# A change to a kernel

A Trainium2 kernel in raw Bass. Each change is traced through the code before it is run; then its result is given, and at the end why.

## The inputs

From the reference program:

~~~python
D_MODEL = 1024
BATCH = 1
SEQ = 256
DEPTH = 2
MEM_LEN = 256
N_EVEN = (DEPTH + 1) // 2
N_ODD = DEPTH // 2
D_FF = 2816
NORM_EPS = 1e-6
ATTN_BLOCK = 128
RET_HEADS = 4
RET_DK = 128
RET_DV = 128
RET_CHUNK = 128
RET_ROPE_BASE = 10000.0
SSM_HEADS = 8
SSM_HEAD_DIM = 64
SSM_D_INNER = SSM_HEADS * SSM_HEAD_DIM
SSM_D_STATE = 64
SSM_GROUPS = 2
SSM_CONV = 4
SSM_CHUNK = 128
SSM_CONV_DIM = SSM_D_INNER + 2 * SSM_GROUPS * SSM_D_STATE
EVEN_SPLITS = (RET_HEADS * RET_DK, RET_HEADS * RET_DK, RET_HEADS * RET_DV, RET_HEADS * RET_DV, SSM_D_INNER, SSM_CONV_DIM, SSM_HEADS)
EVEN_IN = sum(EVEN_SPLITS)
EVEN_MIX = RET_HEADS * RET_DV + SSM_D_INNER
NSA_HEADS = 8
NSA_KV_HEADS = 2
NSA_HEAD_DIM = 64
NSA_CMP_BLOCK = 32
NSA_CMP_STRIDE = 16
NSA_CMP_HIDDEN = 256
NSA_SEL_BLOCK = 64
NSA_TOPN = 16
NSA_WINDOW = 512
NSA_SEL_QBLOCK = 64
NSA_FORCE_SCORE = 1e6
SWA_HEADS = 8
SWA_KV_HEADS = 2
SWA_HEAD_DIM = 64
SWA_WINDOW = 128
ODD_IN = sum(ODD_SPLITS)
XATTN_HEADS = 4
~~~

The reference program's inputs, by name, type and shape:

~~~text
x: float32 [1, 256, 1024]
mem: float32 [1, 256, 1024]
norm_w: float32 [2, 4, 1024]
final_norm_w: float32 [1024]
mem_norm_w: float32 [1024]
ffn_w_gate: float32 [2, 2, 1024, 2816]
ffn_w_up: float32 [2, 2, 1024, 2816]
ffn_w_down: float32 [2, 2, 2816, 1024]
xattn_wq: float32 [2, 1024, 1024]
xattn_wkv: float32 [2, 1024, 2048]
xattn_wo: float32 [2, 1024, 1024]
even_w_in: float32 [1, 1024, 3336]
even_w_out: float32 [1, 1024, 1024]
ssm_conv_w: float32 [1, 4, 768]
ssm_conv_b: float32 [1, 768]
ssm_dt_bias: float32 [1, 8]
ssm_a_log: float32 [1, 8]
ssm_d: float32 [1, 8]
ssm_norm_w: float32 [1, 512]
odd_w_in: float32 [1, 1024, 2072]
odd_w_out: float32 [1, 1024, 1024]
nsa_cmp_pe: float32 [1, 2, 32, 64]
nsa_cmp_w1: float32 [1, 2, 2048, 256]
nsa_cmp_w2: float32 [1, 2, 256, 64]
swa_sinks: float32 [1, 8]
~~~

## The kernel

This version passes the check below. Parts that the changes do not touch are left out, as marked.

~~~python
from contextlib import ExitStack
import numpy as np
import concourse.bass as bass
from concourse import mybir
F32 = mybir.dt.float32
F32R = mybir.dt.float32r
BF16 = mybir.dt.bfloat16
ALU = mybir.AluOpType
ACT = mybir.ActivationFunctionType
AX = mybir.AxisListType
P = 128
SEQ, MEM, D = 256, 256, 1024
# ... lines 13 to 17 left out
CHUNK = KT * CW
EPS = 1e-6
RING = 3
WARM = 13
BIG = 1e30
RET_H, DK = 4, 128
# ... lines 24 to 29 left out
CMP_PAIRS = CMP_BLK // 2
# ... lines 31 to 41 left out
def shape_constants():
# ... lines 43 to 58 left out
    scale = DK ** -0.5
    put("decayT", np.where(diff[:, None, :] >= 0,
                           np.exp(np.maximum(diff, 0)[:, None, :] * log_g[None, :, None]), 0.0) * scale)
    put("zeta", np.exp((P - 1 - i)[:, None] * log_g[None, :]) * scale)
# ... lines 63 to 118 left out
def build(nc, d, out):
    at, n_chunks = chunk_plan()
    ctx = ExitStack()
    with ctx:
        def sb(name, shape, dt=F32):
            return ctx.enter_context(nc.sbuf_tensor(name, shape, dt))
        def LINES(n):
            return -(-n // 32) * 32
        def sem(name):
            return ctx.enter_context(nc.semaphore(name))
        ps = ctx.enter_context(nc.psum_tensor("ps", [P, 8, 512], F32))
        x = sb("x", [P, TT, D])
        xn = sb("xn", [P, TT, D])
        hT = sb("hT", [P, KT, 2, SEQ], F32R)
        hT_hi, hT_lo = hT[:, :, 0, :], hT[:, :, 1, :]
        XC_W = 2 * CMP_PAIRS * 64 + 64
        arena_r = sb("arena_r", [P, LINES(XC_W)], F32R)
        memT_hi = sb("memT_hi", [P, KT, MEM], F32R)
        memT_lo = sb("memT_lo", [P, KT, MEM], F32R)
        raw = sb("raw", [P, RING, CHUNK])
        w_hi = sb("w_hi", [P, RING, CHUNK], F32R)
        w_lo = sb("w_lo", [P, RING, CHUNK], F32R)
        xk = sb("xk", [P, KT, MEM])
        xv = sb("xv", [P, TT, D])
        DT_AT, GATE_AT, SMALL_W = 0, KT * SSM_H, KT * SSM_H + KT * 3 * NH + 120
        small_w = xk[:, :, :].rearrange("p k c -> p (k c)")[:, 1024:1024 + SMALL_W]
        ARENA = 11760
        consts = sb("consts", [P, LINES(CONST_W)])
        arena = sb("arena", [P, LINES(ARENA)])
        small_w_hi = sb("small_w_hi", [P, LINES(SMALL_W)], F32R)
# ... lines 149 to 155 stand in the diff
        half_rstd = sb("half_rstd", [P, 2])
        norm_cols = sb("norm_cols", [P, 9 * KT])
        rstd_mem = sb("rstd_mem", [P, 2])
        first_keys = sb("first_keys", [P, 2, MEM])
        mem_row = sb("mem_row", [P, MEM])
        conv_w = sb("conv_w", [P, CONV_W, XT])
        conv_b = sb("conv_b", [P, XT])
        head_rows = sb("head_rows", [P, 4, SSM_H])
        w2 = sb("w2", [P, 2, 2, HD])
        pe_pairs = sb("pe_pairs", [P, 2, CMP_PAIRS])
        ssm_nw = sb("ssm_nw", [P, SSM_IN])
        def part(at_, shape):
            size = int(np.prod(shape))
            assert at_ + size <= ARENA, (at_, shape)
            v = arena[:, at_:at_ + size]
# ... lines 171 to 188 left out
        norm_w = xk[:, 0:4, :].rearrange("p a b -> p (a b)")
        turned_raw = xn[:, :, :].rearrange("p t (a c) -> p (t a) c", c=SEQ)
        raw_in = [sem(f"raw_in{i}") for i in range(RING)]
        hi_done = sem("hi_done")
        lo_done = sem("lo_done")
        chunks_used = sem("chunks_used")
        small_in = sem("small_in")
        x_in = [sem(f"x_in{t}") for t in range(TT)]
        ident_in = sem("ident_in")
# ... lines 198 to 204 stand in the diff
        smalls_split = sem("smalls_split")
        neg_half_set = sem("neg_half_set")
        sq_done = sem("sq_done")
        rstd_done = sem("rstd_done")
        xn_done = sem("xn_done")
        transposed = sem("transposed")
        hT_hi_done = sem("hT_hi_done")
        hT_done = sem("hT_done")
        x_added = sem("x_added")
# ... lines 214 to 233 left out
        BLOCKS = [(0, 0), (0, 1), (1, 0), (1, 1)]
# ... lines 235 to 240 left out
        def sum_at(v, t):
            return 4 * (v % 2) + 2 * t
# ... lines 243 to 249 left out
        def pieces_of(name):
# ... lines 251 to 272 left out
            return [(("k", D), src[2 * P * i:2 * P * (i + 1), :].rearrange("(k p) c -> p k c", p=P))]
        order = sorted((v, k) for k, v in at.items() if k[0] != "ffn")
        named = {v: k for v, k in order}
        pieces = [len(pieces_of(named[n])) if n in named else 1 for n in range(n_chunks)]
        def landed(n):
            return 16 * sum(pieces[m] for m in range(n % RING, n + 1, RING))
        def parts_of(n):
            slot = n % RING
            return [(w_hi[:, slot, :], w_lo[:, slot, :], raw[:, slot, :])]
# ... lines 282 to 286 left out
        squares_out = part(3072, [TT, 2, 512])
# ... lines 288 to 392 left out
        def small_loads():
# ... lines 394 to 402 left out
            loads += [(head_rows[:, i, :], r.partition_broadcast(P)) for i, r in enumerate(rows)]
# ... lines 404 to 413 left out
        def _(sp):
            def load(n, dst_view, src):
                if n >= RING:
                    sp.wait_ge(lo_done, n - RING + 1)
                sp.dma_start(dst_view, src).then_inc(raw_in[n % RING], 16)
            def named_chunks(first, last):
                for n in range(first, last):
                    if n >= RING:
                        sp.wait_ge(lo_done, n - RING + 1)
                    for (kind, arg), src in pieces_of(named[n]):
                        sp.dma_start(slot_k(n, arg), src).then_inc(raw_in[n % RING], 16)
            def ffn(layer, which, first=False):
# ... lines 426 to 429 left out
                if first:
                    for kh in range(2):
                        ks = slice(4 * kh, 4 * kh + 4)
                        sp.dma_start(turned_raw[:, ks, :], d["xT"][:, ks, :]).then_inc(xT_in[kh], 16)
                        sp.dma_start(slot_k(base, CW)[:, ks, :], gate[0][:, ks, :])\
# ... lines 435 to 438 left out
                def turn(j):
                    for c, (w, width, row) in enumerate(((gate, CW, j + 1), (up, CW, j + 1), (down, D, j))):
                        n = base + 2 + c
                        if not (first and isinstance(j, int) and j == 0 and c == 0):
                            sp.wait_ge(lo_done, j * 3 + (n - RING + 1))
                        sp.dma_start(slot_k(n, width),
                                     w[bass.ds(row, 1)].rearrange("a p k c -> (a p) k c"))\
                          .then_inc(raw_in[n % RING], 16)
                        if first and isinstance(j, int) and j + c == 0:
                            for t in range(TT):
                                sp.dma_start(x[:, t, :], d["x"][0, t * P:(t + 1) * P, :]).then_inc(x_in[t], 16)
                if first:
                    turn(0)
                    turn(1)
                    sp.dma_start(mem_rows, d["mem"][0].rearrange("(t p) c -> p t c", p=P)).then_inc(mem_in, 16)
                    sp.wait_ge(start_done, KT)
                    sp.dma_start(turned_raw, d["memT"][:, :, :]).then_inc(memT_in, 16)
                    tables = small_loads()
                    for j in range(2, 6):
                        turn(j)
                        for dst, src in tables[3 * (j - 2):3 * (j - 1)]:
                            sp.dma_start(dst, src).then_inc(small_in, 16)
                    for j, (a, b) in ((6, (0, 4)), (7, (4, 7))):
                        turn(j)
                        with nc.allow_non_contiguous_dma(reason="a few KB of per-channel columns"):
                            for dst, src in strided_loads()[a:b]:
                                sp.dma_start(dst, src).then_inc(small_in, 16)
                with sp.Fori(8 if first else 0, FJ - 1) as j:
                    turn(j)
                n = base + FFN_CHUNKS - 1
                load(n, slot_k(n, D), down[FJ - 1])
            ffn(0, 0, first=True)
            named_chunks(at["ffn", 0, 0] + FFN_CHUNKS, at["ffn", 0, 1])
            ffn(0, 1)
            named_chunks(at["ffn", 0, 1] + FFN_CHUNKS, at["ffn", 1, 0])
# ... lines 474 to 483 stand in the diff
            made, steps = [0], [0]
            def step(ins):
                steps[0] += 1
                ins.then_inc(act_step, 1)
                act.wait_ge(act_step, steps[0])
            def hi_upto(limit):
                for n in range(made[0], min(limit, n_chunks)):
                    act.wait_ge(raw_in[n % RING], landed(n))
                    if n >= RING:
                        act.wait_ge(chunks_used, n - RING + 1)
                    for hi, _, src in parts_of(n):
                        ins = nc.scalar.activation(hi, src, ACT.Copy)
                    ins.then_inc(hi_done, 1)
                    made[0] = n + 1
            def squares(v, src, ready, tiles=(0, 1)):
                for t in tiles:
                    for h in range(2):
                        ready(t, h)
                        squared = squares_out[:, t, h, :] if v < 2 or v == 9 else xn[:, t, h * 512:(h + 1) * 512]
                        nc.scalar.activation(squared, src[:, t, h * 512:(h + 1) * 512], ACT.Square,
                                             scale=D ** -0.5, accum_out=msum[:, sum_at(v, t) + h:sum_at(v, t) + h + 1])\
                          .then_inc(sq_done, 1)
            def evac_hi(w, dst, tiles=(0, 1)):
                for t in tiles:
                    for kh in range(2):
                        act.wait_ge(transposed, 4 * w + 2 * t + kh + 1)
                        nc.scalar.activation(dst[:, 4 * kh:4 * kh + 4, t * P:(t + 1) * P],
                                             ps[:, 2 * t + kh, :].rearrange("p (k c) -> p k c", c=P),
                                             ACT.Copy).then_inc(hT_hi_done, 1)
            def weighted_hi(v, w, blocks):
                for t, kh in blocks:
                    act.wait_ge(transposed, 4 * w + 2 * t + kh + 1)
                    for k in range(4):
                        nc.scalar.activation(hT_hi[:, 4 * kh + k, t * P:(t + 1) * P],
                                             ps[:, 2 * t + kh, k * P:(k + 1) * P], ACT.Copy,
                                             scale=norm_col(v, 4 * kh + k)).then_inc(cols_hi_done, 1)
            def turned_hi(v, dst, ks, done):
                for k in ks:
                    nc.scalar.activation(dst[:, k, :], turned_raw[:, k, :], ACT.Copy,
                                         scale=norm_col(v, k)).then_inc(done, 1)
            def start():
# ... lines 525 to 530 left out
                nc.scalar.activation(w_hi[:, 0, CHUNK // 2:], raw[:, 0, CHUNK // 2:], ACT.Copy).then_inc(hi_done, 1)
                made[0] = 1
            def row_copy(v, bank):
                act.wait_ge(row_mm, nth(v) + 1)
                nc.scalar.activation(rstd_row, ps[:, bank, 0:SEQ], ACT.Copy).then_inc(row_read, 1)
            def norm(layer, i):
                v = norm_no(layer, i)
                def added(t, h):
                    act.wait_ge(x_added, 4 * (v - 2) + 2 * t + h + 1)
                for t in range(TT):
                    weighted_hi(v, SETS["norm", layer, i], BLOCKS[2 * t:2 * t + 2])
                    squares(v, x, added, tiles=(t,))
                if v == 2:
                    act.wait_ge(mem_row_mm, 1)
                    nc.scalar.activation(mem_row[:, :], ps[:, 5, 0:MEM], ACT.Copy).then_inc(mem_row_done, 1)
                if ("norm", layer, i) in FILL:
                    kv_chunk(*FILL["norm", layer, i])
            def kv_chunk(layer, i):
                if i >= 4:
                    act.wait_ge(chunks_used, at["kv", layer, i] + 1)
                    act.wait_ge(rstd_done, 4)
                    for t in range(TT):
                        ins = nc.scalar.activation(xv[:, t, (i - 4) * CW:(i - 3) * CW],
                                                   ps[:, KV_BANK[layer][i], t * CW:(t + 1) * CW], ACT.Copy,
                                                   scale=rstd_mem[:, t:t + 1])
                    ins.then_inc(v_read, 1)
                hi_upto(at["kv", layer, i] + 4)
            def ffn(layer, which):
                f, base = 2 * layer + which, at["ffn", layer, which]
                def gate_out(j, used):
                    act.wait_ge(chunks_used, used)
                    if not isinstance(j, int) or j + f:
                        act.wait_ge(gate_read, j + f * FJ)
                    nc.scalar.activation(gate_lo, ps[:, 0:2, SEQ:], ACT.Copy).then_inc(gate_copied, 1)
# ... lines 565 to 569 left out
                def up_out(j, used):
                    act.wait_ge(chunks_used, used)
                    if not isinstance(j, int) or j + f:
                        act.wait_ge(up_read, j + f * FJ)
                    nc.scalar.activation(up_lo, ps[:, 2:4, SEQ:], ACT.Copy).then_inc(up_copied, 1)
                def hidden(count, dst):
                    act.wait_ge(mult_done, count)
                    nc.scalar.activation(dst, gu.rearrange("p (k c) -> p k c", k=2),
                                         ACT.Copy).then_inc(gu_hi_done, 1)
                def turn(j, between=lambda c: None):
                    def split(m):
                        act.wait_ge(raw_in[m % RING], (j - 1) * 16 + landed(m))
                        act.wait_ge(chunks_used, (j - 1) * 3 + (m - RING + 1))
                        nc.scalar.activation(w_hi[:, m % RING, :], raw[:, m % RING, :], ACT.Copy).then_inc(hi_done, 1)
# ... lines 584 to 590 left out
                    act.wait_ge(chunks_used, j * 3 + (base + 2))
# ... lines 592 to 596 left out
                if f == 0:
                    squares(0, x, lambda t, h: act.wait_ge(x_in[t], 16))
# ... lines 599 to 606 left out
                if f == 0:
                    for j in range(1, 4):
                        turn(j)
                    turn(4, lambda c: c and squares(1, mem_rows, lambda t, h: act.wait_ge(mem_in, 16), tiles=(c - 1,)))
# ... lines 611 to 629 left out
            def cross(layer):
                u = 4 * layer
                wq, wo = at["wq", layer, 0], at["wo", layer, 0]
                def exponentials(h):
                    act.wait_ge(xs_["nmax"], u + h + 1)
                    for t in range(TT):
                        nc.scalar.activation(cr.p[:, h, t, :], ps[:, 4 + h, t * MEM:(t + 1) * MEM],
                                             ACT.Exp, bias=cr.nmax[:, 2 * h + t:2 * h + t + 1],
                                             accum_out=cr.rs[:, 2 * h + t:2 * h + t + 1]).then_inc(xs_["p_exp"], 1)
# ... lines 639 to 650 left out
                for h in range(XH):
                    act.wait_ge(xs_["pv_mm"], u + h + 1)
                    nc.scalar.activation(hT_hi[:, 2 * h:2 * h + 2, :],
                                         ps[:, h, :].rearrange("p (a c) -> p a c", a=2),
                                         ACT.Copy).then_inc(oT_hi_done, 1)
# ... lines 656 to 658 left out
            def probs_out(u, h):
                act.wait_ge(xs_["p_T"], u + h + 1)
                nc.scalar.activation(cr.pT[:, h, :, :], ps[:, (3, 1, 2, 3)[h], :].rearrange("p (a c) -> p a c", a=2),
                                     ACT.Copy).then_inc(xs_["pT_done"], 1)
            def even():
# ... lines 664 to 684 left out
                for t in range(TT):
                    act.wait_ge(es["xs_T"], t + 1)
                    nc.scalar.activation(ev.xh[:, t, :, :], ps[:, 4 + t, :].rearrange("p (h c) -> p h c", h=SSM_H),
                                         ACT.Copy).then_inc(es["xh_done"], 1)
                act.wait_ge(es["xs_T"], 3)
                nc.scalar.activation(ev.b_tok, ps[:, 3, 0:P], ACT.Copy).then_inc(es["xh_done"], 1)
                for i, e in enumerate((7, 8)):
                    act.wait_ge(chunks_used, E + e + 1)
# ... lines 693 to 701 left out
                for i, e in enumerate((9, 10)):
                    act.wait_ge(chunks_used, E + e + 1)
                    tokens_out(xn[:, :, i * CW:(i + 1) * CW], e % 3, ACT.Silu)
                    hi_upto(E + e + 4)
                for i, dst in enumerate((ev.qT, ev.kT)):
                    for t in range(TT):
                        act.wait_ge(es["qk_T"], 2 * i + t + 1)
                        nc.scalar.activation(dst[:, t, :, :], ps[:, 4 + 2 * i + t, :].rearrange("p (a c) -> p a c", a=4),
                                             ACT.Copy).then_inc(es["qkT_done"], 1)
                for i, e in enumerate((11, 12)):
                    act.wait_ge(chunks_used, E + e + 1)
# ... lines 713 to 715 left out
                nc.scalar.activation(ev.sT, ps[:, 6, :], ACT.Copy).then_inc(es["st_done"], 1)
                kv_chunk(0, 1)
                act.wait_ge(es["ret_kv_mm"], 1)
                nc.scalar.activation(ev.kv, ps[:, 6, :].rearrange("p (a c) -> p a c", a=4),
                                     ACT.Copy).then_inc(es["kvs_done"], 1)
                kv_chunk(0, 2)
                for t in range(TT):
                    act.wait_ge(es["y_ready"], t + 1)
                    nc.scalar.activation(ev.xdt[:, t, :, :], ev.xh[:, t, :, :], ACT.Square,
                                         accum_out=ev.ssr[:, t:t + 1]).then_inc(es["y_sq"], 1)
                act.wait_ge(es["o_read"], 1)
                act.wait_ge(es["y_read"], 1)
                nc.scalar.activation(ev.mt[:, :, 0:4, :], ev.o, ACT.Square).then_inc(es["o_sq"], 1)
# ... lines 729 to 734 left out
            def tokens_out(dst, bank, func):
                for t in range(TT):
                    ins = nc.scalar.activation(dst[:, t, :], ps[:, bank, t * CW:(t + 1) * CW], func,
                                               scale=rstd[:, t:t + 1])
# ... lines 739 to 743 left out
            def odd():
                def weights_read(b):
                    act.wait_ge(os_["pc_T"], b + 1)
                    nc.scalar.activation(od.pcT[0:N_CMP, 2 * b:2 * b + 2, :],
                                         ps[0:N_CMP, 7, :].rearrange("p (h c) -> p h c", h=2),
                                         ACT.Copy).then_inc(os_["pcT_done"], 1)
# ... lines 750 to 755 left out
                nc.scalar.activation(od.gT[0:3 * NH, :], ps[0:3 * NH, 3, 0:SEQ], ACT.Copy).then_inc(os_["gT_done"], 1)
                for c, name in enumerate(ODD_ORDER):
                    if c == 0:
                        act.wait_ge(chunks_used, at["odd", name] + 1)
                        row_copy(6, 6)
                    hi_upto(at["odd", name] + 4)
                    if c == 1:
                        act.wait_ge(os_["gate_T"], 1)
                        act.wait_ge(half_done, HALF_DONE[6])
                        for t in range(TT):
                            ins = nc.scalar.activation(od.gates[:, 24 * t:24 * t + 24],
                                                       ps[:, 3, SEQ + 24 * t:SEQ + 24 * t + 24], ACT.Exp,
                                                       scale=half_rstd[:, t:t + 1])
                        ins.then_inc(os_["gates_done"], 1)
                    if c == 3:
                        act.wait_ge(os_["xc_done"], 1)
                        nc.scalar.activation(od.xc_hi, od.xc.rearrange("p k i g n -> p (k i) (g n)"), ACT.Copy)\
                          .then_inc(os_["xc_hi_done"], 1)
                for kv, name in enumerate(("qs1", "a")):
# ... lines 775 to 779 left out
                    act.wait_ge(chunks_used, at["cmp", 2 * kv + 1] + 1)
                    nc.scalar.activation(od.hid_rows[0:32 + 2 * N_CMP, kv, :], ps[0:32 + 2 * N_CMP, 5 + kv, 0:2 * P],
                                         ACT.Copy).then_inc(os_["hr_done"], 1)
                act.wait_ge(os_["c2_mm"], 1)
                act.wait_ge(os_["zeros_set"], 1)
                for par in range(2):
                    hs = slice(64 * par, 64 * par + 64)
                    last = nc.scalar.activation(od.kcT[hs, :, par, :],
                                                ps[hs, 7, 0:2 * N_CMP].rearrange("p (g n) -> p g n", g=2), ACT.Copy)
# ... lines 789 to 794 left out
                nc.scalar.activation(od.vc[0:N_CMP, :, :], ps[0:N_CMP, 7, 64:192].rearrange("p (g c) -> p g c", g=2),
                                     ACT.Copy).then_inc(os_["c2_read"], 1)
# ... lines 797 to 799 left out
                for u in range(6):
# ... lines 801 to 804 left out
                    for b in range(2):
# ... lines 806 to 808 left out
                        nc.scalar.activation(od.pT[u % 2][:, b, :, :], ps[:, 4 + b, :].rearrange("p (h c) -> p h c", h=4),
                                             ACT.Copy).then_inc(os_["pT_act"], 1)
# ... lines 811 to 818 left out
                    if u in PV_AFTER:
                        r = PV_AFTER.index(u)
                        act.wait_ge(os_["pv_mm"], r + 1)
                        nc.scalar.activation(hT_hi[:, 2 * r:2 * r + 2, :],
                                             ps[:, PV_BANK[r], :].rearrange("p (a c) -> p a c", a=2),
                                             ACT.Copy).then_inc(oT_hi_done, 1)
            def unit_exp(u, t):
# ... lines 826 to 829 left out
                for h in range(4):
                    if t == 0:
                        dst, src = od.p0[i][:, h, :], ps[:, 0, h * P:(h + 1) * P]
                    else:
                        dst, src = od.p1[i][:, h, :], ps[:, 1 + h % 2, (h // 2) * SEQ:(h // 2 + 1) * SEQ]
                    c = 4 * t + h
                    ins = nc.scalar.activation(dst, src, ACT.Exp, bias=od.nmax[i][:, c:c + 1],
                                               accum_out=od.rs[i][:, c:c + 1])
# ... lines 838 to 840 left out
            def small_tables(c):
                if c == 0:
                    act.wait_ge(small_in, SMALL)
                    act.wait_ge(small_w_set, 1)
                    nc.scalar.activation(small_w_hi[:, 0:SMALL_W], small_w, ACT.Copy)
                elif c == 1:
                    nc.scalar.activation(masks[:, :], masks_f, ACT.Copy).then_inc(consts_made, 1)
# ... lines 848 to 850 left out
            nc.scalar.activation(half_rstd[:, :], neg_half[:, 0:2], ACT.Silu)
# ... lines 852 to 857 left out
            cross(0)
            norm(0, 3)
            ffn(0, 1)
            norm(1, 0)
            ffn(1, 0)
            norm(1, 1)
            odd()
            hi_upto(at["wq", 1, 0] + 1)
            norm(1, 2)
# ... lines 867 to 878 stand in the diff
            V = nc.vector
            def step(ins):
                steps[0] += 1
                ins.then_inc(dve_step, 1)
                dve.wait_ge(dve_step, steps[0])
            def lo_upto(limit):
                for n in range(made[0], min(limit, n_chunks)):
                    dve.wait_ge(hi_done, n + 1)
                    for hi, lo, src in parts_of(n):
                        ins = V.tensor_tensor(lo, src, hi.bitcast(F32), ALU.subtract)
# ... lines 889 to 903 stand in the diff
                    dve.wait_ge(cols_hi_done, 16 * (nth(v) - 1) + 4 * b + 4)
                    for k in range(4):
                        ks, ts = 4 * kh + k, slice(t * P, (t + 1) * P)
                        ins = V.scalar_tensor_tensor(hT_lo[:, ks, ts], ps[:, b, k * P:(k + 1) * P],
                                                     norm_col(v, ks), hT_hi[:, ks, ts].bitcast(F32),
                                                     ALU.mult, ALU.subtract)
                    ins.then_inc(hT_done, 1)
            def turned_lo(v, hi, lo, ks, hi_sem, done):
                for k in ks:
# ... lines 913 to 915 left out
            def start():
                turned_lo(0, hT_hi, hT_lo, range(4), start_hi, start_done)
                dve.wait_ge(first_in, 16)
                V.tensor_copy(w_hi[:, 0, 0:CHUNK // 2], raw[:, 0, 0:CHUNK // 2]).then_inc(first_half_done, 1)
                turned_lo(0, hT_hi, hT_lo, range(4, KT), start_hi, start_done)
                dve.wait_ge(first_half_done, 1)
            def k_out(layer, i):
                dve.wait_ge(chunks_used, at["kv", layer, i] + 1)
# ... lines 924 to 927 left out
            def evac_lo(w, hi, lo, tiles=(0, 1)):
                for t in tiles:
                    for kh in range(2):
                        dve.wait_ge(hT_hi_done, 2 * t + kh + 1)
                        ks, ts = slice(4 * kh, 4 * kh + 4), slice(t * P, (t + 1) * P)
                        V.tensor_tensor(lo[:, ks, ts], ps[:, 2 * t + kh, :].rearrange("p (k c) -> p k c", c=P),
                                        hi[:, ks, ts].bitcast(F32), ALU.subtract).then_inc(hT_done, 1)
            def oT_lo(count, k0, bank):
                dve.wait_ge(oT_hi_done, count)
                V.tensor_tensor(hT_lo[:, k0:k0 + 2, :], ps[:, bank, :].rearrange("p (a c) -> p a c", a=2),
                                hT_hi[:, k0:k0 + 2, :].bitcast(F32), ALU.subtract).then_inc(oT_done, 1)
            def add_residual(last_chunk, coef, norm=None):
                r[0] += 1
                lo_upto(last_chunk + 2)
                for t in range(TT):
# ... lines 943 to 948 stand in the diff
                        by = coef if isinstance(coef, float) else coef[:, t:t + 1]
                        V.scalar_tensor_tensor(xs, ps[:, 4 + 2 * t + h, :], by, xs,
                                               ALU.mult, ALU.add).then_inc(x_added, 1)
                        if norm and (t, h) in ((0, 1), (1, 1)):
                            weighted_lo(norm_no(norm[1], norm[2]), SETS[norm],
                                        [(0, 0)] if t == 0 else [(0, 1), (1, 0), (1, 1)])
            def ffn(layer, which):
                f, base = 2 * layer + which, at["ffn", layer, which]
                def gate_sum(j):
                    dve.wait_ge(gate_copied, j + (f * FJ + 1))
                    V.tensor_tensor(gate, gate_lo, ps[:, 0:2, 0:SEQ], ALU.add).then_inc(gate_read, 1)
# ... lines 960 to 963 left out
                def up_sum(j):
                    dve.wait_ge(up_copied, j + (f * FJ + 1))
                    V.tensor_tensor(up, up_lo, ps[:, 2:4, 0:SEQ], ALU.add).then_inc(up_read, 1)
# ... lines 967 to 976 left out
                def turn(j, between=lambda c: None):
                    def split(m):
                        dve.wait_ge(hi_done, (j - 1) * 3 + (m + 1))
                        V.tensor_tensor(w_lo[:, m % RING, :], raw[:, m % RING, :],
                                        w_hi[:, m % RING, :].bitcast(F32), ALU.subtract).then_inc(lo_done, 1)
# ... lines 982 to 1024 left out
                add_residual(base + FFN_CHUNKS - 1, half_rstd, ("norm", layer + which, 1 - which) if f < 3 else None)
            def cross(layer):
# ... lines 1027 to 1032 left out
                def probabilities(h):
                    dve.wait_ge(xs_["p_exp"], 2 * (u + h + 1))
                    step(V.reciprocal(cr.fac[:, 2 * h:2 * h + 2], cr.rs[:, 2 * h:2 * h + 2]))
# ... lines 1036 to 1038 left out
                def queries_read(i):
                    dve.wait_ge(chunks_used, wq + i + 1)
# ... lines 1041 to 1060 left out
            def rotate(e, i):
                E = at["even", "x0"]
                dve.wait_ge(chunks_used, E + e + 1)
# ... lines 1064 to 1067 left out
                for t in range(TT):
                    c, s = (v[:, t, :].unsqueeze(1).to_broadcast([P, 2, 64]) for v in (cosr, sinr))
                    for r, (which, table) in enumerate(((0, c), (1, s), (0, s), (1, c))):
                        ins = V.scalar_tensor_tensor(ev.rot[r][:, t, :, :], pair[:, t, :, :, which],
                                                     rstd[:, t:t + 1], table, ALU.mult, ALU.mult)
                ins.then_inc(es["rot_read"], 1)
            def even():
# ... lines 1075 to 1079 left out
                def taps(c):
                    dve.wait_ge(es["act_read"], c + 1)
                    for tap in (2, 1, 0):
                        for m in range(2):
                            k = 2 * c + m
                            ins = V.scalar_tensor_tensor(ev.xbcT[:, k, :], ev.xpad[:, k, tap:tap + SEQ],
# ... lines 1086 to 1092 left out
                for c in range(3):
                    dve.wait_ge(chunks_used, E + c + 1)
# ... lines 1095 to 1100 left out
                    else:
                        dve.wait_ge(es["dt_T"], 1)
                        for t in range(TT):
                            ins = V.scalar_tensor_tensor(ev.dtr[:, 8 * t:8 * t + 8], ps[:, 3, SEQ + 8 * t:SEQ + 8 * t + 8],
# ... lines 1105 to 1161 left out
                for g, bank in enumerate((0, 2)):
                    ins = V.tensor_tensor(ev.yc[:, 4 * g:4 * g + 4, :], ps[:, bank, 0:256].rearrange(hc, h=4),
# ... lines 1164 to 1175 left out
                V.tensor_tensor(ev.o[:, 1, :, :], ev.o[:, 1, :, :], ps[:, 1, :].rearrange("p (h e) -> p h e", h=RET_H),
                                ALU.add).then_inc(es["o_read"], 1)
# ... lines 1178 to 1180 left out
                V.tensor_reduce(ev.osq.rearrange("p (t h) -> p t h", t=TT),
                                ev.mt[:, :, 0:4, :], axis=AX.X, op=ALU.add).then_inc(es["o_ssq"], 1)
# ... lines 1183 to 1189 left out
                for t in range(TT):
                    ins = V.tensor_tensor(ev.o[:, t, :, :], ev.o[:, t, :, :],
# ... lines 1192 to 1200 left out
            def odd():
                def read(name, b):
                    n = at["odd", name]
                    dve.wait_ge(chunks_used, n + 1)
                    row = rstd_row.unsqueeze(1).to_broadcast([P, 2, SEQ])
                    if name[0] == "q":
                        dst = od.qn if name[1] == "n" else od.qs
# ... lines 1208 to 1215 left out
                    else:
                        j = "swa".index(name)
                        for g in range(2):
                            for par in range(2):
                                gs, at_ = slice(64 * g, 64 * g + 64), slice(64 * par, 64 * par + 64)
# ... lines 1221 to 1246 left out
                for t in range(TT):
                    for par in range(2):
                        src = ps[:, 4, t * 128:(t + 1) * 128].rearrange("p (m n) -> p m n", m=4)
                        ins = V.tensor_tensor(od.pc[:, t, :, :].rearrange("p (m q) n -> p m q n", q=2)[:, :, par, :],
# ... lines 1251 to 1253 left out
                for t in range(TT):
                    ins = V.tensor_tensor(od.pc[:, t, :, :], od.pc[:, t, :, :],
# ... lines 1256 to 1262 left out
                for t in range(TT):
                    ins = V.tensor_tensor(od.pc[:, t, :, :], od.pc[:, t, :, :],
# ... lines 1265 to 1267 left out
                step(V.tensor_scalar(od.csum, od.csum, 1e-30, None, ALU.max))
                step(V.reciprocal(od.csum, od.csum))
                g3 = od.gates.rearrange("p (q b) -> p q b", b=3)
                step(V.tensor_tensor(od.csum, od.csum, g3[:, :, 0], ALU.mult))
# ... lines 1272 to 1292 left out
            def maxima(u):
                a, g = UNITS[u]
                for t in range(TT):
                    dve.wait_ge(os_["s_mm"], 2 * u + t + 1)
                    rows = slice(4 * t, 4 * t + 4)
# ... lines 1298 to 1305 left out
                    if a == 2:
                        step(ins)
                        sink = head_rows[:, 3, 4 * g:4 * g + 4]
                        step(V.scalar_tensor_tensor(nm, sink, -1.0, od.nmax2[:, rows], ALU.mult, ALU.min))
                        ins = V.tensor_tensor(od.es[u % 2][:, rows], nm, sink, ALU.add)
                    ins.then_inc(os_["nmax_done"], 1)
            def probabilities(u):
# ... lines 1313 to 1316 left out
                if a == 2:
                    step(V.tensor_tensor(od.rs[i], od.rs[i], od.es[i], ALU.add))
                step(V.reciprocal(fac, od.rs[i]))
                if a < 2:
                    gate = od.gates.rearrange("p (t h b) -> p t h b", t=TT, b=3)[:, :, 4 * g:4 * g + 4, 1 + a]
                    f2 = fac.rearrange("p (t h) -> p t h", t=TT)
                    step(V.tensor_tensor(f2, f2, gate, ALU.mult))
                for p, f, n in ((od.p0[i], fac[:, 0:4], P), (od.p1[i], fac[:, 4:8], SEQ)):
                    V.tensor_tensor(p, p, f.unsqueeze(2).to_broadcast([P, 4, n]), ALU.mult).then_inc(os_["p_done"], 1)
            def compress_in():
                dve.wait_ge(os_["pick_mm"], 1)
                for kv in range(2):
                    pairs = ps[:, 4, kv * 256:(kv + 1) * 256].rearrange("p (g n i) -> p g n i", g=2, i=8)
                    for half in range(2):
                        for g in range(2):
                            ins = V.tensor_tensor(
# ... lines 1333 to 1335 left out
                                ALU.add)
# ... lines 1337 to 1364 left out
        def _(pool):
            G = nc.gpsimd
            steps = [0]
            def step(ins):
                steps[0] += 1
                ins.then_inc(pool_step, 1)
                pool.wait_ge(pool_step, steps[0])
            def inv_rms(dst, tmp, src, width, count):
                step(G.tensor_scalar(tmp, src, 1.0 / count, EPS, ALU.mult, ALU.add))
                return G.tensor_tensor(dst, tmp, neg_half[:, 0:width], ALU.pow)
# ... lines 1375 to 1386 stand in the diff
                    G.tensor_tensor(dst[:, t:t + 1], msq[:, t:t + 1], neg_half[:, 0:1],
                                    ALU.pow).then_inc(rstd_done, 1)
                if v in HALF_DONE:
# ... lines 1390 to 1395 stand in the diff
                seg_weights(0)
                seg_weights(1)
                for i in range(4):
                    pool.wait_ge(es["rot_read"], i + 1)
                    a, b, c, e = ev.rot
                    dst = ev.q_rot if i < 2 else ev.k_rot
                    for t in range(TT):
                        hs = slice(2 * (i % 2), 2 * (i % 2) + 2)
                        r = [v[:, t, :, :] for v in (a, b, c, e)]
                        G.tensor_tensor(dst[:, t, hs, 0, :], r[0], r[1], ALU.subtract)
                        ins = G.tensor_tensor(dst[:, t, hs, 1, :], r[2], r[3], ALU.add)
                    ins.then_inc(es["rot_done"], 1)
                pool.wait_ge(es["rot_done"], 4)
                G.tensor_tensor(ev.kz, ev.k_rot[:, 0, :, :, :].rearrange("p h a b -> p h (a b)"),
# ... lines 1410 to 1412 left out
                G.tensor_tensor(ev.xh[:, 0], ev.xh[:, 0],
                                head_rows[:, 2, :].unsqueeze(2).to_broadcast([P, SSM_H, HP]), ALU.mult)
                G.tensor_tensor(ev.xh[:, 1], ev.xh[:, 1],
# ... lines 1416 to 1421 left out
            def seg_weights(t):
                pool.wait_ge(es["dta_done"], 1)
                for h in range(SSM_H):
                    G.tensor_scalar(ev.ld[:, t, h, :], const("after"),
                                    ev.dta[:, 8 * t + h:8 * t + h + 1], None, ALU.mult).then_inc(es["ld_done"], 1)
            G.memset(neg_half[:, :], -0.5).then_inc(neg_half_set, 1)
            pool.wait_ge(neg_half_set, 1)
            G.memset(small_w[:, SMALL_W - 120:], 0.0).then_inc(small_w_set, 1)
            norm(0)
            norm(1)
# ... lines 1432 to 1438 stand in the diff
                if v == norm_no(1, 1):
                    pool.wait_ge(hT_done, 4 * SETS["norm", 1, 1] + 4)
# ... lines 1441 to 1446 stand in the diff
            def product3(dst, l_hi, l_lo, r_hi, r_lo, start, stop):
                mm(dst, l_hi, r_hi, start=start, stop=False)
                mm(dst, l_hi, r_lo, start=False, stop=False)
                return mm(dst, l_lo, r_hi, start=False, stop=stop)
            def cols(w, n, k, width, lo, hi):
                return w[:, n % RING, k * width + lo:k * width + hi]
            def to_features(n, dst, a_hi, a_lo, tiles=(0, 1), col0=0, ks=range(KT)):
                for m in tiles:
                    lo, hi = col0 + m * P, col0 + (m + 1) * P
                    for k in ks:
                        last = product3(dst[:, m * SEQ:(m + 1) * SEQ],
                                        cols(w_hi, n, k, CW, lo, hi), cols(w_lo, n, k, CW, lo, hi),
                                        a_hi[:, k, :], a_lo[:, k, :], k == 0, k == KT - 1)
                return last
            def wide_hi(n, bank0, tiles=(0, 1), ks=range(KT)):
                for m in tiles:
                    for k in ks:
                        mm(ps[:, bank0 + m, :], cols(w_hi, n, k, CW, m * P, (m + 1) * P),
                           hT[:, k, :, :].rearrange("p a c -> p (a c)"), start=k == 0, stop=False)
            def wide_hi_rows(n, bank0, t):
                ts = slice(t * P, (t + 1) * P)
                for m in range(2):
                    for k in range(KT):
                        mm(ps[:, bank0 + m, :].rearrange("p (a c) -> p a c", a=2)[:, :, ts],
                           cols(w_hi, n, k, CW, m * P, (m + 1) * P), hT[:, k, :, ts], start=t + k == 0, stop=False)
            def wide_lo(n, bank0):
                for m in range(2):
                    for k in range(KT):
                        last = mm(ps[:, bank0 + m, SEQ:], cols(w_lo, n, k, CW, m * P, (m + 1) * P), hT[:, k, 0, :],
                                  start=False, stop=k == KT - 1)
                return last
            def to_tokens(n, dst, width, a_hi, a_lo, col0=0, tiles=(0, 1), ks=range(KT)):
                for t in tiles:
                    ts = slice(t * P, (t + 1) * P)
                    for k in ks:
                        last = product3(dst[:, t * width:(t + 1) * width], a_hi[:, k, ts], a_lo[:, k, ts],
                                        cols(w_hi, n, k, CW, col0, col0 + width),
                                        cols(w_lo, n, k, CW, col0, col0 + width), k == 0, k == KT - 1)
                return last
            def down(n, a_hi, a_lo, first, final, last_bank=None, between=lambda t, h: None):
                for t in range(TT):
                    ts = slice(t * P, (t + 1) * P)
# ... lines 1489 to 1494 stand in the diff
                                            cols(w_lo, n, k, D, h * 512, (h + 1) * 512),
                                            first and k == 0, final and k == 1)
                        if final and 2 * t + h < 3:
                            last.then_inc(row_done, 1)
                            between(t, h)
                return last
            def used(ins):
                return ins.then_inc(chunks_used, 1)
            def transposes(w, ready, src=xn, blocks=BLOCKS):
# ... lines 1504 to 1510 left out
            def x_ready(v):
                return lambda t, kh: pe.wait_ge(x_added, 4 * (v - 2) + 2 * t + kh + 1)
# ... lines 1513 to 1517 left out
            def norm(v, key):
                if key in FILL:
                    layer, i = FILL[key]
                    transposes(SETS[key], x_ready(v), x, [(1, 0)])
                    if v == 2:
                        pe.wait_ge(rstd_done, 4)
# ... lines 1524 to 1538 left out
            def rstd_rows(v, bank):
                pe.wait_ge(rstd_done, 2 * v + 2)
                rows_of(rstd, bank).then_inc(row_mm, 1)
            def small_features(w0, width):
                for k in range(KT):
                    c0 = w0 + k * width
                    last = product3(ps[:, 3, 0:SEQ], small_w_hi[:, c0:c0 + P], small_w_lo[:, c0:c0 + P],
                                    hT_hi[:, k, :], hT_lo[:, k, :], k == 0, k == KT - 1)
                return last
            def small_tokens(src, width):
                for t in range(TT):
                    c0 = SEQ + t * width
                    last = nc.tensor.transpose(ps[:, 3, c0:c0 + width], src[0:width, t * P:(t + 1) * P],
                                               ident[0:width, 0:width])
                return last
            def ffn(layer, which):
# ... lines 1555 to 1568 left out
                elif f == 3:
# ... lines 1570 to 1809 left out
            def odd():
# ... lines 1811 to 1829 left out
                for c, name in enumerate(ODD_ORDER):
# ... lines 1831 to 1838 left out
                    if c == 3:
                        pe.wait_ge(os_["read"], 3)
                        pe.wait_ge(*kv_out(1, 2))
                        for kv in range(2):
                            for g in range(2):
                                for t in range(TT):
                                    for par in range(2):
                                        c0 = (2 * kv + g) * P + t * 64
# ... lines 1847 to 1853 left out
                def compress(i):
# ... lines 1855 to 1857 left out
                    for k in range(8):
                        pair = 8 * half + k
                        c0 = (kv * CMP_PAIRS + pair) * 64
# ... lines 1861 to 1891 left out
                for t in range(TT):
                    for m in range(4):
                        c0 = 128 * t + 32 * m
# ... lines 1895 to 1929 left out
            def scores(u):
# ... lines 1931 to 1937 left out
                def head(e, t, last=False):
                    hs, m = slice(64 * (e % 2), 64 * (e % 2) + 64), 2 * g + e // 2
# ... lines 1940 to 1942 left out
                    c0 = (e // 2) * SEQ
# ... lines 1944 to 2047 left out
~~~

## The check

Each version is built for the chip and then run in the instruction-level simulator with its race detector on. The run must end, and the outputs must be finite and agree with the reference within bounds. A version can fail by a data race, a semaphore race, a deadlock, NaN or inf, wrong values, a read of memory that it has not written, or a refusal by the build. The simulator fills memory that was never written with NaN and refuses most reads of bytes that still belong to an earlier tile. The race detector takes semaphore waits and drains, with what follows from them, as order. Queue order serves between TensorE's matmuls and transposes, except in the row-tile case below; on another engine it does not order a compute instruction's write after an earlier compute instruction's read, whatever the distance. It also counts as data races, when nothing orders them, two engines on one PSUM bank and 32-partition quadrant, reads included; two matmuls from different row tiles of one tiling mode into one bank and quadrant; and two Pool instructions in which different Q7 cores both read or both write the same 16 partitions, the cores being counted from each operand's start partition. A wait on an engine's compute instruction covers its earlier compute instructions. Most reads of SBUF or PSUM bytes last written under another tensor's name are refused, padding included.

## Change 1, to the kernel above

~~~diff
--- before.py
+++ after.py
@@ -149,7 +149,7 @@
         small_w_lo = sb("small_w_lo", [P, LINES(SMALL_W)], F32R)
         masks_f = xk[:, 0:3, :].rearrange("p a b -> p (a b)")
         masks = sb("masks", [P, MASK_W], BF16)
-        msum = sb("msum", [P, 8])
+        msum = sb("msum", [P, 10])
         msq = sb("msq", [P, 16])
         rstd = sb("rstd", [P, 2])
         neg_half = sb("neg_half", [P, 8])
@@ -198,7 +198,7 @@
         mem_in = sem("mem_in")
         norm_w_in = sem("norm_w_in")
         out_sent = sem("out_sent")
-        x_weighted, last_weighted, last_scaled = (sem(n) for n in ("x_weighted", "last_weighted", "last_scaled"))
+        x_weighted, first_scaled, quarter_done = (sem(n) for n in ("x_weighted", "first_scaled", "quarter_done"))
         consts_made = sem("consts_made")
         small_w_set = sem("small_w_set")
         row_done = sem("row_done")
@@ -474,10 +474,12 @@
             ffn(1, 0)
             named_chunks(at["ffn", 1, 0] + FFN_CHUNKS, at["ffn", 1, 1])
             ffn(1, 1)
-            for t, h in BLOCKS[:3]:
-                sp.wait_ge(xn_done, 2 * t + h + 1)
+            for h in range(2):
                 hs = slice(h * 512, (h + 1) * 512)
-                sp.dma_start(out[0, t * P:(t + 1) * P, hs], xn[:, t, hs]).then_inc(out_sent, 16)
+                sp.wait_ge(first_scaled, h + 1)
+                sp.dma_start(out[0, 0:P, hs], xn[:, 0, hs]).then_inc(out_sent, 16)
+            sp.wait_ge(xn_done, 2)
+            sp.dma_start(out[0, P:2 * P, 512:], xn[:, 1, 512:]).then_inc(out_sent, 16)
             sp.wait_ge(out_sent, 2 * 16 * TT)
         @block.scalar
         def _(act):
@@ -867,12 +869,19 @@
             cross(1)
             norm(1, 3)
             ffn(1, 1)
-            squares(9, x, lambda t, h: act.wait_ge(x_added, 4 * 7 + 2 * t + h + 1))
-            act.wait_ge(rstd_done, 2 * 9 + 2)
-            act.wait_ge(last_weighted, 1)
-            nc.scalar.activation(xn[:, 1, 512:], xn[:, 1, 512:], ACT.Copy, scale=rstd[:, 1:2]).then_inc(last_scaled, 1)
-            act.wait_ge(last_scaled, 1)
-            act.dma_start(out[0, P:2 * P, 512:], xn[:, 1, 512:]).then_inc(out_sent, 16)
+            spans = [(0, 0, 512), (0, 512, 512), (1, 0, 512), (1, 512, 256), (1, 768, 256)]
+            for i, (t, c0, n) in enumerate(spans):
+                act.wait_ge(x_added, 4 * 7 + i + 1)
+                at_ = sum_at(9, 0) + i if i < 4 else 8
+                nc.scalar.activation(squares_out.rearrange("p t h c -> p t (h c)")[:, t, c0:c0 + n], x[:, t, c0:c0 + n],
+                                     ACT.Square, scale=D ** -0.5, accum_out=msum[:, at_:at_ + 1]).then_inc(sq_done, 1)
+            act.wait_ge(rstd_done, 2 * 9 + 1)
+            for h in range(2):
+                hs = slice(h * 512, (h + 1) * 512)
+                act.wait_ge(x_weighted, h + 1)
+                nc.scalar.activation(xn[:, 0, hs], xn[:, 0, hs], ACT.Copy, scale=rstd[:, 0:1]).then_inc(first_scaled, 1)
+            act.wait_ge(xn_done, 1)
+            act.dma_start(out[0, P:2 * P, 0:512], xn[:, 1, 0:512]).then_inc(out_sent, 16)
         @block.vector
         def _(dve):
             made, steps, r = [0], [0], [0]
@@ -889,15 +898,19 @@
                     ins.then_inc(lo_done, 1)
                     made[0] = n + 1
             def norm_rows():
-                hs = slice(512, 1024)
+                dve.wait_ge(chunks_used, n_chunks)
+                xs = x[:, 1, 768:]
+                V.scalar_tensor_tensor(xs, ps[:, 0, 0:256], half_rstd[:, 1:2], xs, ALU.mult, ALU.add).then_inc(x_added, 1)
                 dve.wait_ge(norm_w_in, 16)
-                dve.wait_ge(x_added, 4 * 8)
-                V.tensor_tensor(xn[:, 1, hs], x[:, 1, hs], norm_w[:, hs], ALU.mult).then_inc(last_weighted, 1)
-                for t, h in BLOCKS[:3]:
+                dve.wait_ge(x_added, 4 * 8 + 1)
+                for h in range(2):
                     hs = slice(h * 512, (h + 1) * 512)
-                    dve.wait_ge(rstd_done, 2 * 9 + t + 1)
-                    dve.wait_ge(x_weighted, 2 * t + h + 1)
-                    V.tensor_scalar(xn[:, t, hs], xn[:, t, hs], rstd[:, t:t + 1], None, ALU.mult).then_inc(xn_done, 1)
+                    ins = V.tensor_tensor(xn[:, 1, hs], x[:, 1, hs], norm_w[:, hs], ALU.mult)
+                step(ins)
+                dve.wait_ge(rstd_done, 2 * 9 + 2)
+                for h in range(2):
+                    hs = slice(h * 512, (h + 1) * 512)
+                    V.tensor_scalar(xn[:, 1, hs], xn[:, 1, hs], rstd[:, 1:2], None, ALU.mult).then_inc(xn_done, 1)
             def weighted_lo(v, w, blocks):
                 for t, kh in blocks:
                     b = 2 * t + kh
@@ -943,6 +956,8 @@
                     for h in range(2):
                         if t == 0 or h == 0:
                             dve.wait_ge(row_done, 3 * (r[0] - 1) + 2 * t + h + 1)
+                        elif last_chunk == n_chunks - 1:
+                            dve.wait_ge(quarter_done, 1)
                         else:
                             dve.wait_ge(chunks_used, last_chunk + 1)
                         xs = x[:, t, h * 512:(h + 1) * 512]
@@ -1375,12 +1390,6 @@
             def norm(v):
                 dst = rstd_mem if v == 1 else rstd
                 for t in range(TT):
-                    if v == 9:
-                        for h in range(2 - t):
-                            hs = slice(h * 512, (h + 1) * 512)
-                            pool.wait_ge(norm_w_in, 16)
-                            pool.wait_ge(x_added, 4 * 7 + 2 * t + h + 1)
-                            G.tensor_tensor(xn[:, t, hs], x[:, t, hs], norm_w[:, hs], ALU.mult).then_inc(x_weighted, 1)
                     pool.wait_ge(sq_done, 4 * v + 2 * t + 2)
                     step(G.tensor_scalar(msq[:, t:t + 1], msum[:, sum_at(v, t):sum_at(v, t) + 1], msum[:, sum_at(v, t) + 1:sum_at(v, t) + 2], EPS,
                                          ALU.add, ALU.add))
@@ -1390,6 +1399,21 @@
                     pool.wait_ge(rstd_done, 2 * v + 2)
                     G.tensor_scalar(half_rstd[:, :], rstd[:, :], -1.0 if v == 6 else 0.5, None,
                                     ALU.mult).then_inc(half_done, 2)
+            def last_norm():
+                pool.wait_ge(norm_w_in, 16)
+                for h in range(2):
+                    hs = slice(h * 512, (h + 1) * 512)
+                    pool.wait_ge(x_added, 4 * 7 + h + 1)
+                    G.tensor_tensor(xn[:, 0, hs], x[:, 0, hs], norm_w[:, hs], ALU.mult).then_inc(x_weighted, 1)
+                c0 = sum_at(9, 0)
+                pool.wait_ge(sq_done, 4 * 9 + 2)
+                step(G.tensor_scalar(msq[:, 0:1], msum[:, c0:c0 + 1], msum[:, c0 + 1:c0 + 2], EPS, ALU.add, ALU.add))
+                G.tensor_tensor(rstd[:, 0:1], msq[:, 0:1], neg_half[:, 0:1], ALU.pow).then_inc(rstd_done, 1)
+                pool.wait_ge(sq_done, 4 * 9 + 4)
+                step(G.tensor_scalar(msum[:, 9:10], msum[:, c0 + 2:c0 + 3], msum[:, c0 + 3:c0 + 4], EPS, ALU.add, ALU.add))
+                pool.wait_ge(sq_done, 4 * 9 + 5)
+                step(G.tensor_scalar(msq[:, 1:2], msum[:, 8:9], msum[:, 9:10], None, ALU.add))
+                G.tensor_tensor(rstd[:, 1:2], msq[:, 1:2], neg_half[:, 0:1], ALU.pow).then_inc(rstd_done, 1)
             def even():
                 pool.wait_ge(x_added, 4)
                 G.memset(ev.xpad[:, :, 0:CONV_W - 1], 0.0).then_inc(es["xpad_zero"], 1)
@@ -1432,7 +1456,7 @@
             pool.wait_ge(small_in, SMALL)
             norm(2)
             even()
-            for v in range(3, 10):
+            for v in range(3, 9):
                 norm(v)
                 if v == 8:
                     pool.dma_start(norm_w, d["final_norm_w"].partition_broadcast(P)).then_inc(norm_w_in, 16)
@@ -1441,6 +1465,7 @@
                     G.memset(od.kcT, 0.0)
                     G.memset(od.xc_parts[:, :, 30:32].bitcast(F32), 0.0)
                     G.memset(arena_r[:, XC_W - 64:XC_W].bitcast(F32), 0.0).then_inc(os_["zeros_set"], 1)
+            last_norm()
         @block.tensor
         def _(pe):
             mm = nc.tensor.matmul
@@ -1489,6 +1514,15 @@
                     for h in range(2):
                         if last_bank and t and h:
                             last_bank()
+                        if n == n_chunks - 1 and t and h:
+                            for dst, c0 in ((ps[:, 7, 0:256], 512), (ps[:, 0, 0:256], 768)):
+                                for k in range(2):
+                                    last = product3(dst, a_hi[:, k, ts], a_lo[:, k, ts],
+                                                    cols(w_hi, n, k, D, c0, c0 + 256), cols(w_lo, n, k, D, c0, c0 + 256),
+                                                    c0 == 768 and k == 0, k == 1)
+                                if c0 == 512:
+                                    last.then_inc(quarter_done, 1)
+                            continue
                         for k in range(2):
                             last = product3(ps[:, 4 + 2 * t + h, :], a_hi[:, k, ts], a_lo[:, k, ts],
                                             cols(w_hi, n, k, D, h * 512, (h + 1) * 512),
~~~

### Trace

1. The hunks, in order.
 - `msum` grows from 8 to 10 columns.
 - Semaphores `last_weighted` and `last_scaled` go; `first_scaled` and `quarter_done` come.
 - SP sends `xn[:, 0]` after `first_scaled`, and `xn[:, 1, 512:]` after `xn_done` 2.
 - ACT squares five spans of `x` into `squares_out` and `msum`, scales `xn[:, 0]`, and sends `xn[:, 1, 0:512]`.
 - DVE `norm_rows` first adds bank 0 into `x[:, 1, 768:]`, then weights and scales `xn[:, 1]`.
 - `add_residual` waits on `quarter_done` for the last block.
 - Pool `norm` loses its v == 9 branch, and `last_norm` replaces it; the loop stops at v = 8.
 - PE `down`, in the last chunk at t = h = 1, writes bank 7 columns 0:256, then bank 0 columns 0:256.

2. PE values. Does splitting the last block lose part of the sum? Earlier chunks accumulated output columns 512 to 1023 in bank 7, columns 0 to 511. For `c0 == 512`, start is `c0 == 768 and k == 0`, false, so the last chunk adds onto bank 7 columns 0:256. For `c0 == 768`, k = 0 starts afresh in bank 0 and k = 1 stops. Bank 7 columns 256:512 keep the earlier chunks' sum, and bank 0 holds only the last chunk's share. `add_residual` adds the whole of `ps[:, 7, :]` into `x[:, 1, 512:]`; `norm_rows` adds `ps[:, 0, 0:256]` into `x[:, 1, 768:]` with the same factor `half_rstd[:, 1:2]`. The arithmetic is complete.

3. PE banks. Can bank 0 still be in use by gate? `gate_copied` and `gate_sum` read banks 0 and 1 before the product that feeds this `down`, so its operands cannot be ready earlier. The start flag clears only bank 0's bits, as the Trainium skill's PSUM page states for one bank and the written quadrants; bank 7's accumulation survives. DVE may read bank 7 while PE writes bank 0, which are different banks. The `continue` skips no `row_done`, since block 3 gives none.

4. PE signals. The last matmul of the first quarter raises `quarter_done` to 1. `last` of the second quarter is returned, and the caller's `used` raises `chunks_used` to `n_chunks`. The DVE waits match: 1 for bank 7, `n_chunks` for bank 0. No deadlock appears here, since PE does not need DVE between the two quarters. That same independence matters in step 6.

5. `x_added` counts. Before the last residual it is 28. `add_residual` raises it to 29, 30, 31 and 32; the new instruction in `norm_rows` raises it to 33. ACT's spans wait 29, 30, 31, 32 and 33. Span 3 reads `x[:, 1, 512:768]`, final at 32; span 4 reads `x[:, 1, 768:]`, final at 33. DVE's in-place add touches 768 onward only, so span 3 does not meet it.

6. DVE neighbours. The instruction before `norm_rows` in the printed order is the last one of `add_residual`:
`V.scalar_tensor_tensor(xs, ps[:, 4 + 2 * t + h, :], by, xs, ...).then_inc(x_added, 1)`, with t = h = 1, so it reads and writes `x[:, 1, 512:1024]`. `norm_rows` begins `dve.wait_ge(chunks_used, n_chunks)` and then issues `V.scalar_tensor_tensor(xs, ps[:, 0, 0:256], half_rstd[:, 1:2], xs, ...)` on `x[:, 1, 768:]`. Is the first one's completion awaited? The `dve.wait_ge(x_added, 4 * 8 + 1)` comes after the second instruction, not before it. The earlier text waited `x_added` 32 before touching `x`; no wait for 32 stands on DVE now.

7. Could `chunks_used` carry the order indirectly? Its last increment comes from PE's second-quarter matmul. Between `quarter_done` and that matmul PE issues only six products to bank 7's successor, bank 0 (two k, three matmuls each), with no wait. Nothing in them depends on `x_added` 32. ACT's span 3 waits for 32, but DVE waits on nothing that follows span 3 before the add. So the path stays open. The Trainium skill's Vector engine page says that the drain between two operations does not make a same-engine read after write safe, and that a tail of the just-written tile was read stale; the 256 columns here are precisely a tail. The check also denies that queue order on this engine orders a write after an earlier read, and the second instruction overwrites bytes that the first reads. The two accesses to `x[:, 1, 768:]` are unordered: a data race.

8. Could an unseen line lie between? The call to `norm_rows` is not printed; `ffn` on DVE ends with `add_residual`, and nothing printed adds a wait on `x_added` 32.

9. ACT and Pool counts. `sq_done` stands at 36 after v = 8; the spans take it to 41. `last_norm` waits 38, 40 and 41. `sum_at(9, 0)` is 4, so the columns are 4, 5, 6, 7, then 8 for span 4 and 9 for Pool's partial sum. Column 9 is written through `step` before it is read; EPS is added once per row tile. `rstd_done` stands at 18 and goes to 19 and 20; ACT waits 19, DVE 20.

10. `xn` and output. Pool writes `xn[:, 0]` halves and raises `x_weighted` to 1 and 2; ACT waits each before scaling in place, and SP waits `first_scaled` 1 and 2. DVE writes both halves of `xn[:, 1]`, waits through `step(ins)`, then scales, raising `xn_done` to 1 and 2; ACT's DMA waits 1, SP's waits 2. Four DMAs give `out_sent` 64, which equals `2 * 16 * TT`. Both operands and engines are legal, with one PSUM input in the DVE add.

11. Weighing. Sums, counts and waits elsewhere agree, and no cycle is visible. The one fault is the in-place add on `x[:, 1, 768:]` directly behind the residual add on the same bytes, with only a PE semaphore between. That lack of order holds on every schedule, so the race detector is expected to report it before any value is compared.

Verdict before the run: it fails with a data race (chance of passing: 7 in 100).

### Result

The version failed with a data race.

~~~text
RaceCondition: Single-core race (core 0)
READ(x) without proper synchronization with prior op WRITE(x) which is DVE instruction #820, but this READ is only synchronized with DVE instructions through #816.
Prior Instruction I-2943 : DVE TensorScalarPtr wait:S[quarter_done]>=1 out=[dt.float32@x_set+1536:[[2048, 128], [1, 512]]] in=[dt.float32@ps_set+3584:[[4096, 128], [1, 512]], dt.float32@half_rstd_set+1:[[2, 128], [1, 1]], dt.float32@x_set+1536:[[2048, 128], [1, 512]]] op0=AluOpType.mult reverse0=False op1=AluOpType.add reverse1=False apply_transpose=False is_tensor_scalar_addr=False is_scalar_tensor_tensor=True is_tensor_tensor_scan=False negate_second_output=False  update:S[x_added]++1
Current Instruction I-2945 : DVE TensorScalarPtr wait:S[chunks_used]>=197 out=[dt.float32@x_set+1792:[[2048, 128], [1, 256]]] in=[dt.float32@ps_set:[[4096, 128], [1, 256]], dt.float32@half_rstd_set+1:[[2, 128], [1, 1]], dt.float32@x_set+1792:[[2048, 128], [1, 256]]] op0=AluOpType.mult reverse0=False op1=AluOpType.add reverse1=False apply_transpose=False is_tensor_scalar_addr=False is_scalar_tensor_tensor=True is_tensor_tensor_scan=False negate_second_output=False  update:S[x_added]++1
~~~

## Trying a fix

Steps 6 and 7 found this fault. The prior write, DVE #820 (I-2943, `x_set+1536`, 512 columns), overlaps I-2945 (`x_set+1792`, 256 columns), whose waits cover DVE only through #816. The repair must supply a wait for `x_added` 32 before the second add.

~~~diff
--- before.py
+++ after.py
@@ -899,4 +899,5 @@
                     made[0] = n + 1
             def norm_rows():
+                dve.wait_ge(x_added, 4 * 8)
                 dve.wait_ge(chunks_used, n_chunks)
                 xs = x[:, 1, 768:]
~~~

The residual add at t = h = 1 raises `x_added` to 32, so the new wait orders both its read and its write before the in-place add. The add still supplies 33, which the later waits need. No cycle arises, since count 32 depends only on `quarter_done` and earlier work. What remains is a hidden second fault in the new tail, such as an unordered reuse of `msum`, `xn` or bank 0; the printed counts show none. Chance of passing: 88 in 100.

The patched version passed the check.

The run confirms that the wait for `x_added` 32 closes the reported race and that no second fault shows in the rest of the new tail under this check; the patched version was not run on a chip. It is a cure, with no more order than the two adds need: they can no longer overlap, and every line of the change stays. The word "must" in the try is too strict: the check would also have taken a drain between the two adds as order.

## Why change 1 failed

The deciding rule is the check's: waits and drains, with what follows from them, order accesses, and DVE queue order does not. Before the change, `dve.wait_ge(x_added, 4 * 8)` stood ahead of the first read of `x` in `norm_rows`.

Chip harm is not settled. The stale columns that the Trainium skill's Vector engine page measured were the writer's last 32 or so, in bf16 and with no wait between the two; here the reader starts 256 columns before the writer's end and also waits on PE.

The trace in hindsight. The trace's forecast was right, and by the real cause. Step 6 decided it, by finding `x_added` 33 awaited only after the new add; step 7 closed the one escape, that `chunks_used` might carry the order. Step 3 names `gate_copied` as a reader of banks 0 and 1; it is the semaphore that the copy in `gate_out` raises.

Recounted: `x_added` 28 to 33, `sq_done` 36 to 41, `rstd_done` 18 to 20, `out_sent` 64, `sum_at(9, 0)` 4.

Steps 3, 4 and 8 lean on left-out lines: when bank 0 is free, the caller that raises `chunks_used`, and the call to `norm_rows`. The message settles step 8. The patched version's pass agrees with steps 3 and 4 in the simulator.

To carry over. When two instructions of one engine other than TensorE touch the same bytes and at least one writes them, check that a drain, or a wait that can pass only once the first has completed, stands before the second; a wait placed after the second, or a PE semaphore that does not depend on the first, does not order the two.
